# A change to a kernel

A Trainium2 kernel in Tile for eight cores. Each change is traced through the code before it is run; then its result is given, and at the end why.

## The inputs

From the reference program:

~~~python
D_MODEL = 1024
BATCH = 1
SEQ = 2048
DEPTH = 1
CONV_CH = D_MODEL // 2
CONV_K = 3
N_HEADS = 8
HEAD_DIM = 64
ATTN_W = N_HEADS * HEAD_DIM
Q_BLOCK = 128
IN_WIDTH = 3 * CONV_CH + 3 * ATTN_W + 2 * D_MODEL
N_EXPERTS = 16
N_GROUPS = 4
EXPERTS_PER_GROUP = N_EXPERTS // N_GROUPS
TOP_K = 2
EXPERT_FF = 512
MOE_BLOCK = 128
LN_EPS = 1e-5
DN_ALPHA = (2 * DEPTH) ** 0.25
DN_BETA = (8 * DEPTH) ** -0.25
kernel_name = 'hybrid_conv_stickbreak_groupmoe_deepnorm_adaln'
_drawn_inputs = setup_float32
def setup_float32(seed: int = 0) -> dict:
    key = jax.random.key(0)
    ks = jax.random.split(key, 20)
    nrm = lambda k, shape: jax.random.normal(k, shape, jnp.float32)
    col_scale = jnp.concatenate([
        jnp.ones((2 * CONV_CH,), jnp.float32), jnp.full((CONV_CH,), DN_BETA, jnp.float32),
        jnp.ones((2 * ATTN_W,), jnp.float32), jnp.full((ATTN_W,), DN_BETA, jnp.float32),
        jnp.ones((2 * D_MODEL,), jnp.float32)])
    return {
        'x': nrm(ks[0], (BATCH, SEQ, D_MODEL)),
        'c': nrm(ks[1], (BATCH, D_MODEL)),
        'w_ada': nrm(ks[2], (DEPTH, D_MODEL, 6 * D_MODEL)) * D_MODEL ** -0.5,
        'b_ada': 0.02 * nrm(ks[3], (DEPTH, 6 * D_MODEL)),
        'w_in': nrm(ks[4], (DEPTH, D_MODEL, IN_WIDTH)) * D_MODEL ** -0.5 * col_scale,
        'w_conv': nrm(ks[5], (DEPTH, CONV_K, CONV_CH)) * CONV_K ** -0.5,
        'w_a': nrm(ks[6], (DEPTH, CONV_CH, D_MODEL)) * CONV_CH ** -0.5,
        'w_b': nrm(ks[7], (DEPTH, ATTN_W, D_MODEL)) * ATTN_W ** -0.5,
        'w_o': nrm(ks[8], (DEPTH, D_MODEL, D_MODEL)) * D_MODEL ** -0.5 * DN_BETA,
        'ln1_g': 1.0 + 0.02 * nrm(ks[9], (DEPTH, D_MODEL)),
        'ln1_b': 0.02 * nrm(ks[10], (DEPTH, D_MODEL)),
        'w_router': nrm(ks[11], (D_MODEL, N_EXPERTS)) * D_MODEL ** -0.5,
        'b_router': 0.01 * nrm(ks[12], (N_EXPERTS,)),
        'w_gate': nrm(ks[13], (DEPTH, N_EXPERTS, D_MODEL, EXPERT_FF)) * D_MODEL ** -0.5,
        'w_up': nrm(ks[14], (DEPTH, N_EXPERTS, D_MODEL, EXPERT_FF)) * D_MODEL ** -0.5,
        'w_down': nrm(ks[15], (DEPTH, N_EXPERTS, EXPERT_FF, D_MODEL)) * EXPERT_FF ** -0.5 * DN_BETA,
        'ln2_g': 1.0 + 0.02 * nrm(ks[16], (DEPTH, D_MODEL)),
        'ln2_b': 0.02 * nrm(ks[17], (DEPTH, D_MODEL)),
    }
def setup_float32(seed=0):
    import zlib
    import numpy as np
    out = dict(_drawn_inputs(seed))
    spreads = {}
    factors = {}
    for name, (base, spread) in spreads.items():
        noise = np.random.default_rng([zlib.crc32(name.encode()), seed]).standard_normal(out[name].shape)
        drawn = base * np.exp(spread * noise) if base else spread * noise
        out[name] = __import__('jax').numpy.asarray(drawn.astype(out[name].dtype))
    for name, factor in factors.items():
        out[name] = (out[name] * factor).astype(out[name].dtype)
    return out
def setup_inputs():
    return {k: jnp.asarray(v).astype(jnp.bfloat16) for k, v in setup_float32(0).items()}
~~~

## The kernel

This version passes the check below.

~~~python
from contextlib import ExitStack
from concourse import mybir
import concourse.bass as bass
from concourse.masks import make_identity
AF = mybir.ActivationFunctionType
OP = mybir.AluOpType
F32, BF, I32, U32 = mybir.dt.float32, mybir.dt.bfloat16, mybir.dt.int32, mybir.dt.uint32
AX = mybir.AxisListType
G8 = [list(range(8))]
ALPHA = 2.0 ** 0.25
EPS = 1e-5
MAGIC = 12582912.0
NB = 11
NB0 = 8
def input_shard_spec():
    a8 = ("core_a", "core_b", "hbm")
    return {
        "w_conv": (None, None, a8),
        "w_gate": (None, None, None, "hbm"),
        "w_up": (None, None, None, "hbm"),
        "w_down": (None, None, "hbm", None),
    }
def kernel(tc, ins, outs):
    nc = tc.nc
    V, S, PE, GP, SY = nc.vector, nc.scalar, nc.tensor, nc.gpsimd, nc.sync
    out = outs[0]
    pid = nc.partition_id()
    par = pid % 2
    jv = pid // 2
    def bcast(dst, src, stream, **pat):
        with tc.collective(replica_groups=G8, shared_outs=[dst], sems=1, stream=stream) as cc:
            inc = cc.remote_dma_broadcast_einops(dst, src, remote_sem=cc.sems[0], **pat)
            cc.wait_inc(cc.sems[0], inc, acquire=[dst])
    chain = []
    def bulk(out, in_, eng=None, depth=2):
        d = (eng or SY).dma_start(out=out, in_=in_)
        if len(chain) >= depth:
            tc.add_manual_dep(d.ins, chain[-depth].ins.name, mybir.DependencyInfo(mybir.DependencyClass.Sync, mybir.DependencyReason.DATA), reason="pace bulk loads")
        chain.append(d)
        return d
    mod_d = nc.dram_tensor("mod_d", [32, 128], F32)
    U2 = [nc.dram_tensor(f"U2_{h}", [1024, 1024], BF) for h in range(2)]
    Yc = [nc.dram_tensor(f"Yc_{h}", [1024, 1024], BF) for h in range(2)]
    OG = [nc.dram_tensor(f"OG_{h}", [1024, 1024], BF) for h in range(2)]
    with ExitStack() as es:
        es.enter_context(tc.manual_schedule(engines={mybir.EngineType.PE}))
        P0 = es.enter_context(tc.tile_pool(name="P0", bufs=1))
        PS = es.enter_context(tc.tile_pool(name="PS", bufs=2, space=bass.MemoryType.PSUM))
        PX = es.enter_context(tc.tile_pool(name="PX", bufs=1))
        def px_(shape, dt, kb, name):
            return PX.tile(shape, dt, offset=int(round(kb * 1024)), name=name)
        def p0(shape, dt, name, bufs=1, tag=None):
            return P0.tile(shape, dt, tag=tag or name, bufs=bufs, name=name)
        def psA():
            return PS.tile([128, 1024], F32, tag="A", bufs=2, name="psA")
        def psB():
            return PS.tile([128, 512], F32, tag="B", bufs=4, name="psB")
        def psBh():
            return PS.tile([128, 1024], BF, tag="B", bufs=4, name="psBh")
        def warm(n):
            p = psB()
            for _ in range(n):
                PE.matmul(p[:], lhsT=ident[:], rhs=mask[:, 0, :], start=True, stop=True)
        xo = [p0([128, 1024], BF, f"xo{h}") for h in range(2)]
        for h in range(2):
            SY.dma_start(out=xo[h][:], in_=ins["x"][0][bass.ds(pid * 128 + 1024 * h, 128), :])
        sm_in = p0([30, 128], BF, "sm_in")
        S.dma_start(out=sm_in[0:8, :], in_=ins["c"][0].rearrange("(k p) -> k p", p=128))
        SY.dma_start(out=sm_in[8:14, :], in_=ins["b_ada"][0].rearrange("(s r p) -> r s p", r=8, p=128)[bass.ds(pid, 1)].rearrange("a s p -> (a s) p"))
        S.dma_start(out=sm_in[14:22, :], in_=ins["ln1_g"][0].rearrange("(k p) -> k p", p=128))
        S.dma_start(out=sm_in[22:30, :], in_=ins["ln1_b"][0].rearrange("(k p) -> k p", p=128))
        wcv = p0([128, 3], BF, "wcv")
        S.dma_start(out=wcv[0:64, :], in_=ins["w_conv"][0].rearrange("k c -> c k"))
        wada = px_([128, 8, 6, 128], BF, 32, "wada")
        wsrc = ins["w_ada"][0].rearrange("(k p) n -> p k n", p=128)
        win = ins["w_in"][0].rearrange("(k p) n -> p k n", p=128)
        wh = px_([128, 8, 6, 64], BF, 44, "wh")
        WB = [1536, 2048, 512, 2560, 1024, 0]
        def ld_ada(si):
            return SY.dma_start(out=wada[:, :, si, :], in_=wsrc[:, :, bass.ds(pid * 128 + 1024 * si, 128)])
        def ld_wh(si):
            return SY.dma_start(out=wh[:, :, si, :], in_=win[:, :, bass.ds(pid * 64 + WB[si], 64)])
        def after(d, i):
            tc.add_manual_dep(d.ins, i.ins.name, mybir.DependencyInfo(mybir.DependencyClass.Sync, mybir.DependencyReason.DATA), reason="order of loads")
        for si in range(2):
            ld_ada(si)
        for si in range(2):
            ld_wh(si)
        ident = p0([128, 128], BF, "ident")
        make_identity(nc, ident[:])
        identf = p0([128, 128], F32, "identf")
        V.tensor_copy(out=identf[:], in_=ident[:])
        tri8 = p0([128, 128], BF, "tri8")
        GP.memset(tri8[:], -8.0)
        GP.affine_select(out=tri8[:], in_=tri8[:], pattern=[[-1, 128]], compare_op=OP.is_ge, fill=0.0, base=0, channel_multiplier=1)
        one8 = p0([128, 128], BF, "one8")
        V.memset(one8[:], -8.0)
        mask = p0([128, 2, 512], BF, "mask")
        V.memset(mask[:], 1.0)
        GP.affine_select(out=mask[:], in_=mask[:], pattern=[[-128, 2], [1, 512]], compare_op=OP.is_gt, fill=0.0, base=0, channel_multiplier=-1)
        tris = p0([128, 128], BF, "tris")
        V.memset(tris[:], 1.0)
        GP.affine_select(out=tris[:], in_=tris[:], pattern=[[1, 128]], compare_op=OP.is_gt, fill=0.0, base=0, channel_multiplier=-1)
        ones = p0([128, 128], BF, "ones")
        V.memset(ones[:], 1.0)
        onef = p0([128, 128], F32, "onef")
        V.memset(onef[:], 1.0)
        selt = p0([128, 2, 128], BF, "selt")
        V.memset(selt[:], 0.0)
        for a in range(2):
            for half in range(2):
                GP.affine_select(out=selt[:, a, 64 * a:64 * a + 64], in_=selt[:, a, 64 * a:64 * a + 64], pattern=[[-1, 64]], compare_op=OP.not_equal, fill=1.0, base=-64 * half, channel_multiplier=1)
        iop = p0([128, 1], F32, "iop")
        GP.iota(iop[:], pattern=[[0, 1]], base=0, channel_multiplier=1, allow_small_or_imprecise_dtypes=True)
        iorow = p0([128, 128], BF, "iorow")
        GP.iota(iorow[:], pattern=[[1, 128]], base=1, channel_multiplier=0, allow_small_or_imprecise_dtypes=True)
        iob = p0([128, 8, NB], F32, "iob")
        GP.iota(iob[:], pattern=[[0, 8], [1, NB]], base=0, channel_multiplier=0, allow_small_or_imprecise_dtypes=True)
        iot1 = p0([128, 8, NB], F32, "iot1")
        GP.iota(iot1[:], pattern=[[128, 8], [0, NB]], base=0, channel_multiplier=0, allow_small_or_imprecise_dtypes=True)
        io16 = p0([128, 16], F32, "io16")
        GP.iota(io16[:], pattern=[[1, 16]], base=0, channel_multiplier=0, allow_small_or_imprecise_dtypes=True)
        mhalf = p0([128, 1], F32, "mhalf")
        V.memset(mhalf[:], -0.5)
        xT = [px_([128, 8, 8, 128], BF, 16 * h, f"xT{h}") for h in range(2)]
        xTo = [px_([128, 8, 128], BF, 50 + 2 * h, f"xTo{h}") for h in range(2)]
        def tr_x(h):
            p = psBh()
            for k in range(8):
                PE.transpose(p[:, 128 * k:128 * (k + 1)], xo[h][:, 128 * k:128 * (k + 1)], ident[:])
            return V.tensor_copy(out=xTo[h][:], in_=p[:].rearrange("p (k t) -> p k t", k=8))
        tr_x(0)
        bcast(xT[0][:], xTo[0][:], "x0", repeat="R p k t -> S p R k t")
        pc = psBh()
        PE.transpose(pc[:, 0:30], sm_in[:], ident[0:30, 0:30])
        smT = p0([128, 30], F32, "smT")
        V.tensor_copy(out=smT[:], in_=pc[:, 0:30])
        scf = p0([128, 8], F32, "scf")
        S.activation(scf[:], smT[:, 0:8], AF.Silu)
        sc2 = p0([128, 8, 2], BF, "sc2")
        V.tensor_copy(out=sc2[:, :, 0], in_=scf[:])
        V.tensor_tensor(out=sc2[:, :, 1], in0=scf[:], in1=sc2[:, :, 0], op=OP.subtract)
        def modsec(s0, n, dst, stream):
            pm = psB()
            for m in range(n):
                for k in range(8):
                    PE.matmul(pm[:, 2 * m:2 * m + 2], lhsT=wada[:, k, s0 + m, :], rhs=sc2[:, k, :], start=(k == 0), stop=(k == 7))
            mo = p0([128, n], F32, f"modo{s0}")
            pm3 = pm[:, 0:2 * n].rearrange("p (m a) -> p m a", a=2)
            V.tensor_tensor(out=mo[:], in0=pm3[:, :, 0], in1=smT[:, 8 + s0:8 + s0 + n], op=OP.add)
            i = V.tensor_tensor(out=mo[:], in0=pm3[:, :, 1], in1=mo[:], op=OP.add)
            bcast(dst[:], mo[:], stream, repeat="R p f -> S p R f")
            return i
        modA = p0([128, 8, 2], F32, "modA")
        modB = p0([128, 8, 4], F32, "modB")
        mi_ = modsec(0, 2, modA, "mod")
        for si in range(2, 6):
            after(ld_wh(si), mi_)
        xc1 = tr_x(1)
        after(xc1, mi_)
        bcast(xT[1][:], xTo[1][:], "x1", repeat="R p k t -> S p R k t")
        s1p = p0([128, 8], F32, "s1p")
        V.tensor_scalar(out=s1p[:], in0=modA[:, :, 1], scalar1=1.0, scalar2=None, op0=OP.add)
        wcf = p0([128, 3], F32, "wcf")
        V.tensor_copy(out=wcf[0:64, :], in_=wcv[0:64, :])
        uo = px_([128, 8, 2, 128], BF, 54, "uo")
        def mod_x(h):
            for k in range(8):
                i = (GP if h and k % 2 else V).tensor_scalar(out=xT[h][:, :, k, :], in0=xT[h][:, :, k, :], scalar1=s1p[:, k:k + 1], scalar2=modA[:, k, 0:1], op0=OP.mult, op1=OP.add)
            return i
        qd = p0([128, 2048], BF, "qd")
        kd = p0([128, 8, 128], BF, "kd")
        vs = p0([128, 16, 64], BF, "vs")
        catA = p0([128, 2048], BF, "catA")
        catC = p0([128, 2048], BF, "catC", tag="rT")
        vT = px_([128, 2048], BF, 90, "vT")
        hb = px_([128, 2050], F32, 94, "hb")
        ccs = px_([128, 512], F32, 102.125, "ccs")
        cbs = px_([128, 512], F32, 104.125, "cbs")
        acc = px_([128, 512], F32, 106.125, "acc")
        coo = px_([128, 512], BF, 108.125, "coo")
        V.memset(hb[0:64, 0:2], 0.0)
        LO = [127.25, 120.25, 109.25, 90]
        Ls = [None] * 4
        def pairs(t4):
            return [(jp, 256 if jp == 2 * t4 + 1 else 0, jp >= 2 * t4) for jp in range(2 * t4 + 2)]
        def Lview(t4, jp, o):
            return Ls[t4][:, 1024 * jp:1024 * jp + 2 * (512 - o)].rearrange("p (b n) -> p b n", b=2)
        def zmm(p, jp, t4, o, stop):
            for b in range(2):
                PE.matmul(p[:, 512 * b:512 * b + 512 - o], lhsT=kd[64 * b:64 * b + 64, jp, :], rhs=qd[64 * b:64 * b + 64, 512 * t4 + o:512 * (t4 + 1)], start=True, stop=stop)
        def pv2(p, o):
            return p[:].rearrange("p (b n) -> p b n", b=2)[:, :, 0:512 - o]
        zq = []
        def zpair():
            if not zq:
                return
            t4, jp, o, diag = zq.pop(0)
            if Ls[t4] is None:
                Ls[t4] = px_([128, 2048 * t4 + 1536], BF, LO[t4], f"L{t4}")
            p = psA()
            zmm(p, jp, t4, o, True)
            Lv = Lview(t4, jp, o)
            S.activation(Lv, pv2(p, o), AF.Softplus, scale=0.125)
            if diag:
                V.tensor_tensor(out=Lv, in0=Lv, in1=mask[:, :, 0:512 - o], op=OP.mult)
        def conv_pre(t4):
            hs = lambda o: hb[0:64, o + 512 * t4:o + 512 * (t4 + 1)]
            V.tensor_scalar(out=acc[0:64, :], in0=hs(2), scalar1=wcf[0:64, 2:3], scalar2=None, op0=OP.mult)
            V.scalar_tensor_tensor(out=acc[0:64, :], in0=hs(1), scalar=wcf[0:64, 1:2], in1=acc[0:64, :], op0=OP.mult, op1=OP.add)
            V.scalar_tensor_tensor(out=acc[0:64, :], in0=hs(0), scalar=wcf[0:64, 0:1], in1=acc[0:64, :], op0=OP.mult, op1=OP.add)
            GP.tensor_tensor(out=coo[0:64, :], in0=acc[0:64, :], in1=cbs[0:64, :], op=OP.mult)
        def vtr(t4):
            pv = psBh()
            for i in range(4):
                PE.transpose(pv[:, 64 * i:64 * (i + 1)], vT[64:128, 512 * t4 + 128 * i:512 * t4 + 128 * (i + 1)], ident[64:128, 64:128])
            V.tensor_copy(out=vs[:, 4 * t4:4 * t4 + 4, :], in_=pv[:, 0:256].rearrange("p (a b) -> p a b", a=4))
        def conv_post(t4):
            p = psB()
            PE.matmul(p[:], lhsT=selt[0:64, bass.ds(par, 1), :].rearrange("p a m -> p (a m)"), rhs=coo[0:64, :], start=True, stop=True)
            V.tensor_copy(out=catC[:, 512 * t4:512 * (t4 + 1)], in_=p[:])
        caC = p0([128, 4, 2, 128], BF, "caC")
        def a2a_conv(h):
            rc = p0([128, 8, 128], BF, "catr", bufs=2)
            bcast(rc[:], catC[:, 1024 * h:1024 * (h + 1)], "a2a", rearrange="R p (S i) -> S p R i")
            rc4 = rc[:].rearrange("p (r a) t -> p r a t", a=2)
            V.tensor_tensor(out=caC[:, :, h, :], in0=rc4[:, :, 0, :], in1=rc4[:, :, 1, :], op=OP.add)
        def proj(t4):
            h, r0 = t4 // 2, 4 * (t4 % 2)
            ts = slice(512 * t4, 512 * (t4 + 1))
            ps3 = []
            for m in range(3):
                p = psB()
                for k in range(8):
                    PE.matmul(p[:], lhsT=wh[:, k, 2 * m:2 * m + 2, :], rhs=xT[h][:, r0:r0 + 4, k, :], start=(k == 0), stop=(k == 7))
                    if k % 4 == 3:
                        zpair()
                ps3.append(p)
                if m == 0:
                    S.copy(out=qd[0:64, ts], in_=p[0:64, :])
                    V.tensor_copy(out=qd[64:128, ts], in_=p[0:64, :])
                    pk = p[64:128, :].rearrange("p (a b s) -> p a b s", a=2, b=2)
                    S.copy(out=kd[0:64, 2 * t4:2 * t4 + 2, :], in_=pk[:, :, 0, :])
                    V.tensor_copy(out=kd[64:128, 2 * t4:2 * t4 + 2, :], in_=pk[:, :, 1, :])
                    if t4 > 0:
                        vtr(t4 - 1)
                if m == 1:
                    S.copy(out=ccs[0:64, :], in_=p[0:64, :])
                    V.tensor_copy(out=vT[64:128, ts], in_=p[64:128, :])
                    if t4 > 0:
                        conv_post(t4 - 1)
                        if t4 == 2:
                            a2a_conv(0)
                if m == 2:
                    S.copy(out=cbs[0:64, :], in_=p[64:128, :])
                    V.tensor_tensor(out=hb[0:64, 2 + 512 * t4:2 + 512 * (t4 + 1)], in0=p[0:64, :], in1=ccs[0:64, :], op=OP.mult)
            conv_pre(t4)
            zq.extend((t4,) + q for q in pairs(t4))
        gab = p0([128, 16, 256], BF, "gab")
        def vrow(nm, name, kb=None):
            t = p0([128, 1024], BF, name) if kb is None else px_([128, 1024], BF, kb, name)
            bulk(t[:], ins[nm][0].partition_broadcast(128))
            return t
        wg2s = []
        def ld_gate(m2):
            wg2 = px_([128, 8, 256], BF, 32 + 4 * (m2 % 3), f"wg2_{m2}")
            bulk(wg2[:], win[:, :, 3072 + 256 * m2:3072 + 256 * (m2 + 1)])
            wg2s.append(wg2)
        def gate(m2):
            if m2 + 2 < 8:
                ld_gate(m2 + 2)
            wg2 = wg2s[m2]
            p = psB()
            for a in range(2):
                for k in range(8):
                    PE.matmul(p[:, 256 * a:256 * (a + 1)], lhsT=wg2[:, k, 128 * a:128 * (a + 1)], rhs=uo[:, k].rearrange("p h t -> p (h t)"), start=(k == 0), stop=(k == 7))
            V.tensor_copy(out=gab[:, 2 * m2:2 * m2 + 2, :], in_=p[:].rearrange("p (a n) -> p a n", a=2))
        mx0 = mod_x(0)
        for si in range(2, 6):
            after(ld_ada(si), mx0)
        warm(26)
        wr = p0([128, 8, 16], BF, "wr")
        after(bulk(wr[:], ins["w_router"][:, :].rearrange("(k p) n -> p k n", p=128)), mx0)
        brt = p0([128, 16], BF, "brt")
        after(bulk(brt[:], ins["b_router"][:].partition_broadcast(128)), mx0)
        wo = px_([128, 8, 1024], BF, 74, "wo")
        wosrc = ins["w_o"][0].rearrange("(k p) n -> p k n", p=128)
        bulk(wo[:, 0:4], wosrc[:, 0:4])
        bulk(wo[:, 4:8], wosrc[:, 4:8])
        proj(0)
        proj(1)
        modsec(2, 4, modB, "mod")
        for k in range(8):
            for h in range(2):
                GP.tensor_scalar(out=uo[:, k, h], in0=xTo[h][:, k, :], scalar1=s1p[:, k:k + 1], scalar2=modA[:, k, 0:1], op0=OP.mult, op1=OP.add)
        for m2 in range(2):
            ld_gate(m2)
        mod_x(1)
        proj(2)
        wab = px_([128, 2, 4, 1024], BF, 58, "wab")
        bulk(wab[:, 0], ins["w_a"][0].rearrange("(r p) n -> p r n", p=128))
        proj(3)
        vtr(3)
        mcs = p0([128, 4, 8], F32, "mcs")
        V.tensor_copy(out=mcs[:], in_=modB[:].rearrange("p r s -> p s r"))
        V.tensor_scalar(out=mcs[:, 0], in0=mcs[:, 0], scalar1=0.5, scalar2=None, op0=OP.mult)
        V.tensor_scalar(out=mcs[:, 2], in0=mcs[:, 2], scalar1=1.0, scalar2=None, op0=OP.add)
        mc = mcs[:].rearrange("p s r -> p (s r)")
        pmt = psB()
        PE.transpose(pmt[0:32, 0:128], mc, identf[:])
        modr = px_([32, 128], F32, 131, "modr")
        V.tensor_copy(out=modr[:], in_=pmt[0:32, 0:128])
        bulk(mod_d[:, :], modr[:])
        def brow(q, t):
            bulk(t[:], mod_d[q:q + 8, :].rearrange("q p -> (q p)").partition_broadcast(128))
            return t
        zpair()
        g2c = p0([128, 8], F32, "g2c")
        b2c = p0([128, 8], F32, "b2c")
        V.tensor_tensor(out=b2c[:], in0=mcs[:, 2], in1=smT[:, 22:30], op=OP.mult)
        V.tensor_tensor(out=b2c[:], in0=b2c[:], in1=mcs[:, 1], op=OP.add)
        V.tensor_tensor(out=g2c[:], in0=mcs[:, 2], in1=smT[:, 14:22], op=OP.mult)
        wr2 = p0([128, 8, 2, 16], F32, "wr2")
        V.tensor_tensor(out=wr2[:, :, 0, :], in0=wr[:], in1=g2c[:].unsqueeze(2).broadcast_to([128, 8, 16]), op=OP.mult)
        V.tensor_tensor(out=wr2[:, :, 1, :], in0=wr[:], in1=b2c[:].unsqueeze(2).broadcast_to([128, 8, 16]), op=OP.mult)
        cl = p0([128, 32], F32, "cl")
        for m2 in range(8):
            gate(m2)
            if m2 == 2:
                conv_post(3)
                a2a_conv(1)
            if m2 == 4:
                pcl = psB()
                for k in range(8):
                    PE.matmul(pcl[:, 0:32], lhsT=onef[:], rhs=wr2[:, k].rearrange("p a e -> p (a e)"), start=(k == 0), stop=(k == 7))
                V.tensor_copy(out=cl[:], in_=pcl[:, 0:32])
            zpair()
        bulk(wab[:, 1], ins["w_b"][0].rearrange("(r p) n -> p r n", p=128))
        g1r = brow(0, px_([128, 1024], F32, 52, "g1r"))
        sc2r = brow(16, px_([128, 1024], F32, 44, "sc2r"))
        l1g, l1b = vrow("ln1_g", "l1g"), vrow("ln1_b", "l1b")
        sh2r = brow(8, px_([128, 1024], F32, 40, "sh2r"))
        g2r = brow(24, p0([128, 1024], F32, "g2r"))
        G2 = p0([128, 1024], BF, "G2")
        B2 = p0([128, 1024], BF, "B2")
        GP.tensor_tensor(out=G2[:], in0=l1g[:], in1=sc2r[:], op=OP.mult)
        GP.tensor_tensor(out=sc2r[:], in0=l1b[:], in1=sc2r[:], op=OP.mult)
        GP.tensor_tensor(out=B2[:], in0=sc2r[:], in1=sh2r[:], op=OP.add)
        zt = p0([128, 256], BF, "zt")
        GP.memset(zt[:], 0.0)
        wgu = px_([128, 8, 4, 512], BF, 0, "wgu")
        for g in range(4):
            bulk(wgu[:, :, g, 0:256], ins["w_gate"][0][bass.ds(jv + 4 * g, 1)].rearrange("e (k p) f -> p (e k) f", p=128))
            bulk(wgu[:, :, g, 256:512], ins["w_up"][0][bass.ds(jv + 4 * g, 1)].rearrange("e (k p) f -> p (e k) f", p=128))
        def zero_y(h):
            for i in range(4):
                bulk(Yc[h][256 * i:256 * (i + 1), :].flatten().rearrange("(p q d) -> p q d", p=128, d=256), zt[:].unsqueeze(1).broadcast_to([128, 8, 256]))
        zero_y(0)
        th = gab
        def th_piece(i):
            S.activation(th[:, 2 * i:2 * i + 2], gab[:, 2 * i:2 * i + 2], AF.Tanh, scale=0.5)
        caA = [p0([128, 4, 128], BF, f"caA{h}") for h in range(2)]
        flat = [(t4, n) + q for t4 in range(4) for n, q in enumerate(pairs(t4)[::-1])]
        po_ = [None] * 4
        Sc_ = [None]
        at_ = {}
        def p2_front(i):
            t4, n, jp, o, diag = flat[i]
            if n == 0:
                po_[t4] = psB()
            p = psA()
            Lv = Lview(t4, jp, o)
            Sc = Sc_[0]
            zmm(p, jp, t4, o, False)
            T = p0([128, 512], BF, "ST", bufs=4)
            if n == 0:
                V.memset(T[:, 0:256], 0.0)
                V.tensor_copy(out=T[:, 256:512], in_=Lv[:, 1, :])
            else:
                V.tensor_tensor(out=T[:], in0=Sc[:], in1=Lv[:, 1, :], op=OP.add)
            PE.matmul(p[:, 0:512 - o], lhsT=tri8[:], rhs=Lv[:, 0, :], start=False, stop=False)
            PE.matmul(p[:, 512:1024 - o], lhsT=tri8[:], rhs=Lv[:, 1, :], start=False, stop=(n == 0))
            if n > 0:
                PE.matmul(p[:, 512:1024 - o], lhsT=one8[:], rhs=Sc[:, o:512], start=False, stop=True)
            PE.matmul(p[:, 0:512 - o], lhsT=one8[:], rhs=T[:, o:512], start=False, stop=True)
            if jp > 0:
                Sn = p0([128, 512], BF, "ST", bufs=4)
                if o:
                    V.tensor_copy(out=Sn[:, 0:o], in_=T[:, 0:o])
                V.tensor_tensor(out=Sn[:, o:512], in0=T[:, o:512], in1=Lv[:, 0, :], op=OP.add)
                Sc_[0] = Sn
            A = p0([128, 2, 512], BF, "At", bufs=3)
            Av = A[:, :, 0:512 - o]
            S.activation(Av, pv2(p, o), AF.Exp, scale=0.125)
            if diag:
                V.tensor_tensor(out=Av, in0=Av, in1=mask[:, :, 0:512 - o], op=OP.mult)
            at_[i] = A
        def p2_back(i):
            t4, n, jp, o, diag = flat[i]
            A, po, last = at_.pop(i), po_[t4], n == 2 * t4 + 1
            for b in range(2):
                PE.matmul(po[64 * b:64 * b + 64, o:512], lhsT=vs[:, 2 * jp + b, :], rhs=A[:, b, 0:512 - o], start=(n == 0), stop=last, skip_group_check=True)
            if last:
                pos_ = px_([128, 512], BF, 50, f"pos{t4}")
                V.tensor_copy(out=pos_[:], in_=po[:])
                return lambda: p2_sel(t4, pos_)
            return None
        def p2_sel(t4, pos_):
            p = psB()
            PE.matmul(p[:], lhsT=selt[:, bass.ds(par, 1), :].rearrange("p a m -> p (a m)"), rhs=pos_[:], start=True, stop=True)
            V.tensor_copy(out=catA[:, 512 * t4:512 * (t4 + 1)], in_=p[:])
            if t4 % 2:
                a2a_attn(t4 // 2)
        def a2a_attn(h):
            rc = p0([128, 8, 128], BF, "catr", bufs=2)
            bcast(rc[:], catA[:, 1024 * h:1024 * (h + 1)], "a2a", rearrange="R p (S i) -> S p R i")
            rc4 = rc[:].rearrange("p (r a) t -> p r a t", a=2)
            V.tensor_tensor(out=caA[h][:], in0=rc4[:, :, 0, :], in1=rc4[:, :, 1, :], op=OP.add)
        def conv_branch(d2):
            p = psB()
            for d in range(2):
                for r in range(4):
                    PE.matmul(p[:, 256 * d:256 * (d + 1)], lhsT=wab[:, 0, r, 128 * (2 * d2 + d):128 * (2 * d2 + d + 1)], rhs=caC[:, r].rearrange("p h t -> p (h t)"), start=(r == 0), stop=(r == 3))
            V.scalar_tensor_tensor(out=th[:, 2 * d2:2 * d2 + 2, :], in0=th[:, 2 * d2:2 * d2 + 2, :], scalar=1.0, in1=p[:].rearrange("p (d n) -> p d n", d=2), op0=OP.add, op1=OP.mult)
        x1 = [px_([128, 1024], F32, 32 + 4 * h, f"x1{h}") for h in range(2)]
        GA = [p0([128, 8, 16], F32, f"GA{h}") for h in range(2)]
        def norm_stats(r):
            st = p0([128, 2, 6], F32, "st", bufs=2)
            for i in range(2):
                V.bn_stats(out=st[:, i, :], in_=r[:, 512 * i:512 * (i + 1)])
            mv = p0([128, 2], F32, "mv", bufs=2)
            V.bn_aggr(out=mv[:], in_=st[:].rearrange("p a b -> p (a b)"))
            ve = p0([128, 1], F32, "ve", bufs=2)
            V.tensor_scalar(out=ve[:], in0=mv[:, 1:2], scalar1=EPS, scalar2=None, op0=OP.add)
            rs = p0([128, 1], F32, "rs", bufs=2)
            GP.tensor_tensor(out=rs[:], in0=ve[:], in1=mhalf[:], op=OP.pow)
            return mv, rs
        def merge(h):
            hsl = slice(128 * h, 128 * (h + 1))
            mg = px_([128, 8, 128], BF, 48, f"mg{h}")
            for a in range(2):
                p = psB()
                for d in range(4):
                    for r in range(4):
                        PE.matmul(p[:, 128 * d:128 * (d + 1)], lhsT=wab[:, 1, r, 512 * a + 128 * d:512 * a + 128 * (d + 1)], rhs=caA[h][:, r, :], start=(r == 0), stop=(r == 3))
                V.scalar_tensor_tensor(out=mg[:, 4 * a:4 * a + 4], in0=th[:, 8 + 4 * a:12 + 4 * a, hsl], scalar=1.0, in1=p[:].rearrange("p (d n) -> p d n", d=4), op0=OP.add, op1=OP.mult)
                V.tensor_tensor(out=mg[:, 4 * a:4 * a + 4], in0=mg[:, 4 * a:4 * a + 4], in1=th[:, 4 * a:4 * a + 4, hsl], op=OP.add)
            yield
            r = px_([128, 1024], F32, 40 + 4 * h, f"r{h}")
            for n in range(2):
                p = psB()
                for k in range(8):
                    PE.matmul(p[:], lhsT=mg[:, k, :], rhs=wo[:, k, 512 * n:512 * (n + 1)], start=(k == 0), stop=(k == 7))
                V.tensor_tensor(out=r[:, 512 * n:512 * (n + 1)], in0=p[:], in1=g1r[:, 512 * n:512 * (n + 1)], op=OP.mult)
                V.scalar_tensor_tensor(out=r[:, 512 * n:512 * (n + 1)], in0=xo[h][:, 512 * n:512 * (n + 1)], scalar=ALPHA, in1=r[:, 512 * n:512 * (n + 1)], op0=OP.mult, op1=OP.add)
                yield
            rT = p0([128, 8, 128], F32, "rT")
            for a in range(2):
                p = psB()
                for k in range(4):
                    PE.transpose(p[:, 128 * k:128 * (k + 1)], r[:, 128 * (4 * a + k):128 * (4 * a + k + 1)], identf[:])
                S.copy(out=rT[:, 4 * a:4 * a + 4], in_=p[:].rearrange("p (k t) -> p k t", k=4))
            yield
            pl_ = psB()
            for k in range(8):
                PE.matmul(pl_[:, 0:16], lhsT=rT[:, k, :], rhs=wr2[:, k, 0, :], start=(k == 0), stop=(k == 7))
            mv, rs = norm_stats(r)
            lg = p0([128, 16], F32, "lg", bufs=2)
            cm = p0([128, 16], F32, "cm", bufs=2)
            V.tensor_scalar(out=cm[:], in0=cl[:, 0:16], scalar1=mv[:, 0:1], scalar2=None, op0=OP.mult)
            V.tensor_tensor(out=lg[:], in0=pl_[:, 0:16], in1=cm[:], op=OP.subtract)
            V.scalar_tensor_tensor(out=lg[:], in0=lg[:], scalar=rs[:], in1=cl[:, 16:32], op0=OP.mult, op1=OP.add)
            af = p0([128, 16], F32, "af", bufs=2)
            S.activation(af[:], lg[:], AF.Tanh, scale=0.5)
            V.tensor_scalar(out=r[:], in0=r[:], scalar1=mv[:, 0:1], scalar2=rs[:], op0=OP.subtract, op1=OP.mult)
            u2 = px_([128, 1024], BF, 56, f"u2{h}")
            V.tensor_tensor(out=u2[:], in0=r[:], in1=G2[:], op=OP.mult)
            V.tensor_tensor(out=u2[:], in0=u2[:], in1=B2[:], op=OP.add)
            bcast(U2[h][:, :], u2[:], "u2", repeat="R p d -> S (R p) d")
            V.tensor_scalar(out=af[:], in0=af[:], scalar1=0.5, scalar2=0.5, op0=OP.mult, op1=OP.add)
            sel = p0([128, 16], F32, "sel", bufs=2)
            V.tensor_tensor(out=sel[:], in0=af[:], in1=brt[:], op=OP.add)
            s4 = sel[:].rearrange("p (g a b) -> p g a b", a=2, b=2)
            mx = p0([128, 4, 2], F32, "mx", bufs=2)
            mn = p0([128, 4, 2], F32, "mn", bufs=2)
            V.tensor_tensor(out=mx[:], in0=s4[:, :, :, 0], in1=s4[:, :, :, 1], op=OP.max)
            V.tensor_tensor(out=mn[:], in0=s4[:, :, :, 0], in1=s4[:, :, :, 1], op=OP.min)
            t1 = p0([128, 4, 4], F32, "t1", bufs=2)
            V.tensor_tensor(out=t1[:, :, 0], in0=mx[:, :, 0], in1=mx[:, :, 1], op=OP.max)
            V.tensor_tensor(out=t1[:, :, 1], in0=mx[:, :, 0], in1=mx[:, :, 1], op=OP.min)
            V.tensor_tensor(out=t1[:, :, 2], in0=mn[:, :, 0], in1=mn[:, :, 1], op=OP.max)
            V.tensor_tensor(out=t1[:, :, 3], in0=t1[:, :, 1], in1=t1[:, :, 2], op=OP.max)
            gs = p0([128, 8], F32, "gs", bufs=2)
            V.memset(gs[:, 4:8], -1e30)
            V.tensor_tensor(out=gs[:, 0:4], in0=t1[:, :, 0], in1=t1[:, :, 3], op=OP.add)
            g8 = p0([128, 8], F32, "g8", bufs=2)
            gi = p0([128, 8], U32, "gi", bufs=2)
            V.max(out=g8[:], in_=gs[:])
            V.max_index(out=gi[:], in_max=g8[:], in_values=gs[:])
            gf = p0([128, 1], F32, "gf", bufs=2)
            V.tensor_copy(out=gf[:], in_=gi[:, 0:1])
            pen = p0([128, 4], F32, "pen", bufs=2)
            V.tensor_scalar(out=pen[:], in0=io16[:, 0:4], scalar1=gf[:], scalar2=-1e30, op0=OP.not_equal, op1=OP.mult)
            ms = p0([128, 4, 4], F32, "ms", bufs=2)
            V.tensor_tensor(out=ms[:], in0=sel[:].rearrange("p (g j) -> p g j", j=4), in1=pen[:].unsqueeze(2).broadcast_to([128, 4, 4]), op=OP.add)
            msf = ms[:].rearrange("p g j -> p (g j)")
            m8 = p0([128, 8], F32, "m8", bufs=2)
            mi = p0([128, 8], U32, "mi", bufs=2)
            V.max(out=m8[:], in_=msf)
            V.max_index(out=mi[:], in_max=m8[:], in_values=msf)
            ef = p0([128, 2], F32, "ef", bufs=2)
            V.tensor_copy(out=ef[:], in_=mi[:, 0:2])
            o2 = p0([128, 16], F32, "o2", bufs=2)
            o1 = p0([128, 16], F32, "o1", bufs=2)
            V.tensor_scalar(out=o1[:], in0=io16[:], scalar1=ef[:, 0:1], scalar2=None, op0=OP.is_equal)
            V.scalar_tensor_tensor(out=o2[:], in0=io16[:], scalar=ef[:, 1:2], in1=o1[:], op0=OP.is_equal, op1=OP.add)
            gt = p0([128, 16], F32, "gt", bufs=2)
            sm = p0([128, 1], F32, "sm", bufs=2)
            V.tensor_tensor(out=gt[:], in0=o2[:], in1=af[:], op=OP.mult)
            V.tensor_reduce(out=sm[:], in_=gt[:], axis=AX.X, op=OP.add)
            V.reciprocal(out=sm[:], in_=sm[:])
            V.tensor_scalar(out=gt[:], in0=gt[:], scalar1=sm[:], scalar2=None, op0=OP.mult)
            bcast(GA[h][:], gt[:], "ga", repeat="R p e -> S p R e")
            GP.tensor_tensor(out=x1[h][:], in0=r[:], in1=l1g[:], op=OP.mult)
            GP.tensor_tensor(out=x1[h][:], in0=x1[h][:], in1=l1b[:], op=OP.add)
        def dispatch(h):
            def d(shape, dt, name):
                return p0(shape, dt, name, bufs=2)
            gl = d([128, 8, 4], F32, "gl")
            V.tensor_copy(out=gl[:].unsqueeze(3), in_=GA[h][:].rearrange("p r (g j) -> p r g j", j=4)[:, :, :, bass.ds(jv, 1)])
            m = d([128, 8, 4], F32, "m")
            mbf = d([128, 8, 4], BF, "mbf")
            V.tensor_scalar(out=mbf[:], in0=gl[:], scalar1=0.0, scalar2=None, op0=OP.is_gt)
            V.tensor_scalar(out=m[:], in0=gl[:], scalar1=0.0, scalar2=None, op0=OP.is_gt)
            pp = psB()
            mf = mbf[:].rearrange("p t g -> p (t g)")
            PE.matmul(pp[:, 32:64], lhsT=ones[:], rhs=mf, start=True, stop=True)
            PE.matmul(pp[:, 0:32], lhsT=tris[:], rhs=mf, start=True, stop=True)
            tot = d([128, 4, 8], F32, "tot")
            V.tensor_copy(out=tot[:], in_=pp[:, 32:64].rearrange("p (t g) -> p g t", g=4))
            cnt = d([128, 4], F32, "cnt")
            V.tensor_reduce(out=cnt[:], in_=tot[:], axis=AX.X, op=OP.add)
            cum = d([128, 4, 8], F32, "cum")
            V.tensor_tensor_scan(out=cum[:].rearrange("p g t -> p (g t)"), data0=onef[:, 0:32], data1=tot[:].rearrange("p g t -> p (g t)"), initial=0.0, op0=OP.mult, op1=OP.add)
            nbf = d([128, 5], F32, "nbf")
            V.memset(nbf[:, 0:1], 0.0)
            V.tensor_scalar(out=nbf[:, 1:5], in0=cnt[:], scalar1=63.5, scalar2=1.0 / 128, op0=OP.add, op1=OP.mult)
            V.tensor_scalar(out=nbf[:, 1:5], in0=nbf[:, 1:5], scalar1=MAGIC, scalar2=-MAGIC, op0=OP.add, op1=OP.add)
            V.tensor_tensor(out=cnt[:], in0=cnt[:], in1=cum[:, :, 7], op=OP.subtract)
            V.tensor_tensor(out=cum[:], in0=cum[:], in1=tot[:], op=OP.subtract)
            nbc = d([128, 5], F32, "nbc")
            V.tensor_tensor_scan(out=nbc[:], data0=onef[:, 0:5], data1=nbf[:], initial=0.0, op0=OP.mult, op1=OP.add)
            pos = d([128, 8, 4], F32, "pos")
            V.scalar_tensor_tensor(out=pos[:], in0=pp[:, 0:32].rearrange("p (t g) -> p t g", g=4), scalar=1.0, in1=cum[:].rearrange("p g t -> p t g"), op0=OP.add, op1=OP.add)
            off = d([128, 4], F32, "off")
            V.scalar_tensor_tensor(out=off[:], in0=nbc[:, 0:4], scalar=128.0, in1=cnt[:], op0=OP.mult, op1=OP.add)
            gtk = d([128, 8], F32, "gtk")
            V.tensor_reduce(out=gtk[:], in_=gl[:], axis=AX.X, op=OP.add)
            V.tensor_tensor(out=pos[:], in0=pos[:], in1=off[:].unsqueeze(1).broadcast_to([128, 8, 4]), op=OP.add)
            V.tensor_tensor(out=pos[:], in0=pos[:], in1=m[:], op=OP.mult)
            ptk = d([128, 8], F32, "ptk")
            V.tensor_reduce(out=ptk[:], in_=pos[:], axis=AX.X, op=OP.add)
            blk = d([128, 8], F32, "blk")
            V.tensor_scalar(out=blk[:], in0=ptk[:], scalar1=-64.5, scalar2=1.0 / 128, op0=OP.add, op1=OP.mult)
            V.tensor_scalar(out=blk[:], in0=blk[:], scalar1=MAGIC, scalar2=-MAGIC, op0=OP.add, op1=OP.add)
            low = d([128, 8], BF, "low")
            V.scalar_tensor_tensor(out=low[:], in0=blk[:], scalar=-128.0, in1=ptk[:], op0=OP.mult, op1=OP.add)
            eqh = d([128, 8, NB], F32, "eqh")
            V.tensor_tensor(out=eqh[:], in0=iob[:], in1=blk[:].unsqueeze(2).broadcast_to([128, 8, NB]), op=OP.is_equal)
            yield None
            eql = p0([128, 8, 128], BF, "eql", bufs=2, tag="catr")
            V.tensor_tensor(out=eql[:], in0=iorow[:].unsqueeze(1).broadcast_to([128, 8, 128]), in1=low[:].unsqueeze(2).broadcast_to([128, 8, 128]), op=OP.is_equal)
            rh = d([128, 8, 3, NB], BF, "rh")
            V.tensor_tensor(out=rh[:, :, 0, :], in0=eqh[:], in1=iot1[:], op=OP.mult)
            V.tensor_scalar(out=rh[:, :, 2, :], in0=eqh[:], scalar1=iop[:], scalar2=None, op0=OP.mult)
            V.tensor_tensor(out=rh[:, :, 1, :], in0=eqh[:], in1=gtk[:].unsqueeze(2).broadcast_to([128, 8, NB]), op=OP.mult)
            pix = psB()
            for t in range(8):
                PE.matmul(pix[:, 0:2 * NB], lhsT=eql[:, t, :], rhs=rh[:, t, 0:2].rearrange("p a b -> p (a b)"), start=(t == 0), stop=False, skip_group_check=True)
            for t in range(8):
                PE.matmul(pix[:, 0:NB], lhsT=eql[:, t, :], rhs=rh[:, t, 2, :], start=False, stop=(t == 7), skip_group_check=True)
            ixg = d([128, NB], U32, "ixg")
            V.tensor_copy(out=ixg[:], in_=pix[:, 0:NB])
            tg = d([128, NB], F32, "tg")
            V.tensor_copy(out=tg[:], in_=pix[:, NB:2 * NB])
            inv = d([128, NB], F32, "inv")
            ixs = d([128, NB], U32, "ixs")
            V.tensor_scalar(out=inv[:], in0=tg[:], scalar1=0.0, scalar2=8192.0, op0=OP.is_equal, op1=OP.mult)
            V.tensor_tensor(out=ixs[:], in0=pix[:, 0:NB], in1=inv[:], op=OP.add)
            eb = d([128, NB + 1], F32, "eb")
            V.tensor_scalar(out=eb[:, 0:NB], in0=iob[:, 0, :], scalar1=nbc[:, 1:2], scalar2=None, op0=OP.is_ge)
            for g in (2, 3):
                V.scalar_tensor_tensor(out=eb[:, 0:NB], in0=iob[:, 0, :], scalar=nbc[:, g:g + 1], in1=eb[:, 0:NB], op0=OP.is_ge, op1=OP.add)
            V.tensor_copy(out=eb[:, NB:NB + 1], in_=nbc[:, 4:5])
            ebi = d([128, NB + 1], I32, "ebi")
            V.tensor_copy(out=ebi[:], in_=eb[:])
            yield ixg, ixs, tg, ebi
        def expert_pipe(seq, tabs, kb, fill=None):
            Xs, XTs, hs, er, scat = {}, {}, {}, {}, {}
            def gather(i):
                h, b = seq[i]
                ixg = tabs[h][0]
                X = px_([128, 1024], BF, kb + 2 * (i % 4), f"X{h}_{b}")
                GP.indirect_dma_start(out=X[:], out_offset=None, in_=U2[h][:, :], in_offset=bass.IndirectOffsetOnAxis(ap=ixg[:, b:b + 1], axis=0))
                Xs[i] = X
            def tr(i):
                h, b = seq[i]
                ebi = tabs[h][3]
                er[i] = PE.value_load(ebi[0:1, b:b + 1], min_val=0, max_val=3)
                X = Xs.pop(i)
                pt = psBh()
                for k in range(8):
                    PE.transpose(pt[:, 128 * k:128 * (k + 1)], X[:, 128 * k:128 * (k + 1)], ident[:])
                XT = px_([128, 8, 128], BF, kb + 8 + 2 * (i % 3), f"XT{h}_{b}")
                S.copy(out=XT[:], in_=pt[:].rearrange("p (k t) -> p k t", k=8))
                XTs[i] = XT
            def gu(i, mid):
                h, b = seq[i]
                XT, e = XTs.pop(i), er[i]
                pg = psB()
                for k in range(8):
                    if k == 5:
                        mid()
                    PE.matmul(pg[:], lhsT=XT[:, k, :], rhs=wgu[:, k, bass.ds(e, 1), :].rearrange("p a f -> p (a f)"), start=(k == 0), stop=(k == 7))
                sg = px_([128, 256], BF, kb + 14 + 0.5 * (i % 2), f"sg{h}_{b}")
                S.activation(sg[:], pg[:, 0:256], AF.Silu)
                hh = px_([128, 256], BF, kb + 15 + 0.5 * (i % 2), f"hh{h}_{b}")
                V.tensor_tensor(out=hh[:], in0=sg[:], in1=pg[:, 256:512], op=OP.mult)
                hs[i] = hh
            def htr(i):
                h, b = seq[i]
                hh = hs.pop(i)
                ph = psBh()
                for k in range(2):
                    PE.transpose(ph[:, 128 * k:128 * (k + 1)], hh[:, 128 * k:128 * (k + 1)], ident[:])
                hT = px_([128, 2, 128], BF, 106 + 0.5 * (i % 2), f"hT{h}_{b}")
                V.tensor_copy(out=hT[:], in_=ph[:, 0:256].rearrange("p (k t) -> p k t", k=2))
                hs[i] = hT
            def down(i):
                h, b = seq[i]
                ixs, tk = tabs[h][1:3]
                hT, e = hs.pop(i), er[i]
                py = psA()
                for n in range(2):
                    for k in range(2):
                        PE.matmul(py[:, 512 * n:512 * (n + 1)], lhsT=hT[:, k, :], rhs=wd[:, k, bass.ds(e, 1), 512 * n:512 * (n + 1)].rearrange("p a f -> p (a f)"), start=(k == 0), stop=(k == 1))
                Y = px_([128, 1024], BF, 107 + 2 * (i % 3), f"Y{h}_{b}")
                S.mul(out=Y[:], in_=py[:], mul=tk[:, b:b + 1])
                d = GP.indirect_dma_start(out=Yc[h][:, :], out_offset=bass.IndirectOffsetOnAxis(ap=ixs[:, b:b + 1], axis=0), in_=Y[:], in_offset=None, bounds_check=1023, oob_is_err=False)
                for o in scat.setdefault(h, []):
                    tc.declare_no_dep(d.ins, o.ins, reason="blocks of a core pair hold different tokens")
                scat[h].append(d)
            n, issued = len(seq), 0
            for i in range(n):
                if i == 0:
                    while issued < min(3, n):
                        gather(issued)
                        issued += 1
                    tr(0)
                if i + 1 < n:
                    tr(i + 1)
                if i < 2 and fill:
                    fill(-1 - i)
                gu(i, (lambda: htr(i - 1)) if i else (lambda: None))
                if i:
                    down(i - 1)
                if fill:
                    fill(i)
                while issued < min(i + 4, n) and seq[issued][0] in tabs:
                    gather(issued)
                    issued += 1
            htr(n - 1)
            down(n - 1)
        def ret(h):
            rv = []
            for n in range(2):
                t = px_([128, 8, 512], BF, [58, 0][h] + 8 * n, f"rv{h}{n}")
                bcast(t[:], Yc[h][:, 512 * n:512 * (n + 1)], f"y{n}", rearrange="R (S i) d -> S i R d")
                rv.append(t)
            return rv
        def finish(h, rv):
            r2 = px_([128, 1024], F32, 40 + 4 * h, f"r2{h}")
            for n in range(2):
                p = psB()
                for r in range(8):
                    PE.matmul(p[:], lhsT=ident[:], rhs=rv[n][:, r, :], start=(r == 0), stop=(r == 7))
                V.tensor_tensor(out=r2[:, 512 * n:512 * (n + 1)], in0=p[:], in1=g2r[:, 512 * n:512 * (n + 1)], op=OP.mult)
                V.scalar_tensor_tensor(out=r2[:, 512 * n:512 * (n + 1)], in0=x1[h][:, 512 * n:512 * (n + 1)], scalar=ALPHA, in1=r2[:, 512 * n:512 * (n + 1)], op0=OP.mult, op1=OP.add)
            mv, rs = norm_stats(r2)
            ob = px_([128, 1024], BF, 56, f"ob{h}")
            V.tensor_scalar(out=ob[:], in0=r2[:], scalar1=mv[:, 0:1], scalar2=rs[:], op0=OP.subtract, op1=OP.mult)
            V.tensor_tensor(out=ob[:], in0=ob[:], in1=l2g[:], op=OP.mult)
            V.tensor_tensor(out=ob[:], in0=ob[:], in1=l2b[:], op=OP.add)
            og = px_([128, 8, 1024], BF, [74, 16][h], f"og{h}")
            bcast(og[:], ob[:], "o", repeat="R p d -> S p R d")
            SY.dma_start(out=out[0][1024 * h:1024 * (h + 1), :].rearrange("(r p) d -> p r d", p=128), in_=og[:])
        sel = None
        m0 = merge(0)
        d0 = dispatch(0)
        nxt = lambda g: next(g, None)
        for i in range(len(flat) + 1):
            if i < 8:
                th_piece(i)
            if i < len(flat):
                p2_front(i)
            if i > 0:
                s2 = p2_back(i - 1)
            if sel:
                sel()
            sel = s2 if i > 0 else None
            if i < 4:
                conv_branch(i)
            for _ in range({10: 1, 12: 2, 13: 1, 14: 2}.get(i, 0)):
                nxt(m0)
            if i == 13:
                wd = px_([128, 2, 4, 1024], BF, 117, "wd")
                for g in range(4):
                    bulk(wd[:, :, g, :], ins["w_down"][0][bass.ds(jv + 4 * g, 1)].rearrange("e (k p) f -> p (e k) f", p=128))
                l2g, l2b = vrow("ln2_g", "l2g", 113), vrow("ln2_b", "l2b", 115)
                zero_y(1)
        sel()
        next(d0)
        warm(12)
        m1 = merge(1)
        nxt(m1)
        tabs = {0: next(d0)}
        for _ in range(3):
            nxt(m1)
        d1 = dispatch(1)
        rvs = {}
        def fill(i):
            if i == -1:
                nxt(m1)
                nxt(m1)
            elif i == 3:
                next(d1)
            elif i == 5:
                tabs[1] = next(d1)
            elif i == NB0:
                nblk = nc.values_load(tabs[0][3][0:1, NB:NB + 1], min_val=0, max_val=NB)
                with tc.If(nblk > NB0):
                    expert_pipe([(0, b) for b in range(NB0, NB)], tabs, 58)
                rvs[0] = ret(0)
            elif i == 2 * NB0 - 5:
                finish(0, rvs[0])
        expert_pipe([(h, b) for h in range(2) for b in range(NB0)], tabs, 90, fill)
        nblk = nc.values_load(tabs[1][3][0:1, NB:NB + 1], min_val=0, max_val=NB)
        with tc.If(nblk > NB0):
            expert_pipe([(1, b) for b in range(NB0, NB)], tabs, 90)
        warm(30)
        rvs[1] = ret(1)
        finish(1, rvs[1])
~~~

## The check

Each version is built for the chip and then run in the instruction-level simulator with its race detector on. The run must end, and the outputs must be finite and agree with the reference within bounds. A version can fail by a data race, a semaphore race, a deadlock, NaN or inf, wrong values, a read of memory that it has not written, or a refusal by the build. The simulator fills memory that was never written with NaN and refuses most reads of bytes that still belong to an earlier tile. Tile gives a tile its slot at its first write; tiles of one tag take their slots in the order in which the code first writes them, while other ready work may be reordered; a deadlock over slots is found when the kernel is built.

## Change 1, to the kernel above

~~~diff
--- before.py
+++ after.py
@@ -1,6 +1,7 @@
 from contextlib import ExitStack
 from concourse import mybir
 import concourse.bass as bass
+from concourse.libnrt import PhysicalAddress, get_dma_mask_from_physical, logical_to_physical_core_id
 from concourse.masks import make_identity
 AF = mybir.ActivationFunctionType
 OP = mybir.AluOpType
@@ -31,6 +32,22 @@
         with tc.collective(replica_groups=G8, shared_outs=[dst], sems=1, stream=stream) as cc:
             inc = cc.remote_dma_broadcast_einops(dst, src, remote_sem=cc.sems[0], **pat)
             cc.wait_inc(cc.sems[0], inc, acquire=[dst])
+    def to_rank0(dst, src, stream, arrived):
+        with tc.collective(replica_groups=G8, shared_outs=[dst[:]], sems=1, stream=stream) as cc:
+            for arm in tc.SwitchCoreId([mybir.EngineType.Pool, mybir.EngineType.SP], n=256):
+                first = arm.logical - arm.logical % 8
+                def phys(r):
+                    return logical_to_physical_core_id(first + r, arm.node_id_4)
+                def mask(r):
+                    return get_dma_mask_from_physical(phys(r), phys(0))
+                rank = arm.logical % 8
+                if rank == 0:
+                    cc.wait_entry_barrier(synchronizes=[dst[:]])
+                    cc.wait_inc(cc.sems[0], sum(mask(r).bit_count() for r in range(1, 8)), acquire=[dst[:]])
+                    arrived()
+                else:
+                    pa = PhysicalAddress.from_phys(phys(0), node_id=arm.node_id_4)
+                    cc.remote_dma(dst[:, rank, :], src, remote_sem=cc.sems[0], pid=pa.pnc, routing_id=pa.rid, dma_engine_mask=mask(rank))
     chain = []
     def bulk(out, in_, eng=None, depth=2):
         d = (eng or SY).dma_start(out=out, in_=in_)
@@ -692,8 +709,13 @@
             V.tensor_tensor(out=ob[:], in0=ob[:], in1=l2g[:], op=OP.mult)
             V.tensor_tensor(out=ob[:], in0=ob[:], in1=l2b[:], op=OP.add)
             og = px_([128, 8, 1024], BF, [74, 16][h], f"og{h}")
-            bcast(og[:], ob[:], "o", repeat="R p d -> S p R d")
-            SY.dma_start(out=out[0][1024 * h:1024 * (h + 1), :].rearrange("(r p) d -> p r d", p=128), in_=og[:])
+            dst = out[0][1024 * h:1024 * (h + 1), :].rearrange("(r p) d -> p r d", p=128)
+            if h == 0:
+                bcast(og[:], ob[:], "o", repeat="R p d -> S p R d")
+                SY.dma_start(out=dst, in_=og[:])
+            else:
+                SY.dma_start(out=dst[:, 0, :], in_=ob[:])
+                to_rank0(og, ob[:], "o", lambda: SY.dma_start(out=dst[:, 1:8, :], in_=og[:, 1:8, :]))
         sel = None
         m0 = merge(0)
         d0 = dispatch(0)
~~~

### Trace

1. The diff, hunk by hunk.
- Imports: three names from `concourse.libnrt`: `PhysicalAddress`, `get_dma_mask_from_physical`, `logical_to_physical_core_id`. No memory is touched.
- `to_rank0(dst, src, stream, arrived)`: a collective with one semaphore over `G8`, a switch over core ids on Pool and SP, a wait arm for rank 0 and a send arm for ranks 1 to 7.
- `finish`: the DRAM view is named `dst`; h = 0 keeps `bcast` plus the full store; h = 1 stores `ob` to `dst[:, 0, :]` directly, then calls `to_rank0(og, ob[:], "o", ...)`, whose callback stores `og[:, 1:8, :]`. No tile, tag or bank is added.

2. Names. Inside `to_rank0`, `dst` is the tile `og`, so `dst[:]` and `dst[:, rank, :]` index a tile. Inside `finish`, `dst` is the DRAM view, and the lambda closes over that one. Can the two be confused? No: the lambda is defined in `finish` and takes no argument. `arrived()` is called only where `rank == 0`. `og` is bound per call of `finish`, and the lambda is used before the call returns.

3. Shapes and engines. `ob` is `[128, 1024]` BF; `og[:, rank, :]` is `[128, 1024]` BF. For rank 1 the send goes to bytes 2048 to 4095 of the `og` row; for rank 4, 8192 to 10239; for rank 7, 14336 to 16383. The last equals the end of a 16 KiB row. The store `dst[:, 1:8, :]` is `[128, 7, 1024]` on both sides. Its outermost dimension is the partition, and its last dimension is contiguous. No cast occurs, since `ob`, `og` and the passing store into `out` already agree in dtype, so SP is a legal issuer of this plain store: the Trainium skill's DMA page ties casts and accumulation to GpSimd and gives simple loads and stores to Sync.

4. Row placement. `xo[h]` is loaded from `pid * 128 + 1024 * h`, so core r owns rows 1024 + 128r of half 1. `dst` splits rows as `(r p)`, so slot r of `dst` is that block. On rank 0, `dst[:, 0, :]` from `ob` gives rows 1024 to 1151, and slots 1 to 7 carry ranks 1 to 7. All eight blocks of half 1 are then present on rank 0 in the order the broadcast gave.

5. Unwritten reads. Slot 0 of `og` is never written in h = 1. Is it read? `og[:, 1:8, :]` is the only read, so no. `acquire=[dst[:]]` names slot 0 but moves no bytes.

6. What occupies bytes 16 to 32 KiB before? `og` for h = 1 has offset 16 and 16 KiB, lying over `wgu` (0 to 32 KiB). `rv` for h = 1 is 0 to 16 KiB, two tiles of 8 × 512 × 2 = 8 KiB. `r2` is 44 to 48, `x1` 36 to 40, `ob` 56 to 58: none overlaps `og`.
A remote sender could in principle write while rank 0 still reads `wgu`. Sender r has `ob` only after `ret(1)`, where it waits for rank 0's share of `Yc[1]`. Rank 0 sends that share only after its scatters into `Yc[1]`, which follow every `gu` that reads `wgu`, the conditional pipe included. So sender r's data depends on rank 0's last `wgu` read through a chain of completions. Besides that, `shared_outs=[dst[:]]` declares the region to the collective's entry barrier.

7. Entry barrier. Rank 0 calls `cc.wait_entry_barrier(synchronizes=[dst[:]])`; the other arms call only `cc.remote_dma`. Do the senders go without a barrier? `bcast` also has no explicit wait, only a send call and `wait_inc`, so a send call may carry it; rank 0 makes no send, which fits its explicit wait. The body of `remote_dma` is left out. The data chain in step 6 covers the memory hazard either way.

8. Semaphore counts. Rank 0 waits for `sum(mask(r).bit_count() for r in range(1, 8))`: seven terms. Rank r sends with `dma_engine_mask=mask(rank)`, and `mask(r)` is the same function of `phys(r)` and `phys(0)` on both sides. If each mask held 16 bits, the wait would be 112 and the arrivals 7 × 16 = 112. The Trainium skill's DMA page says each participating engine's last descriptor posts a strongly ordered +1, which fits one count per mask bit; how the remote form fills its engines is in an unseen line. One semaphore shared by several DMAs can pass early when an intermediate value is awaited, but here the wait is for the total of all seven, so no partial fill satisfies it.

9. The arms of ranks 1 to 7 call no `wait_inc` on that semaphore, and no increment is sent to them. The only target is `phys(0)`, so nothing is left pending there. Stream `"o"` was used by `finish(0)`, where rank 0 waited for the full broadcast. Could an h = 1 increment meet the h = 0 wait? `finish(0)` precedes this one in program order on the same stream, and the second collective starts with an entry barrier in which rank 0 takes part. No third collective follows on `"o"`, so differing counts across arms have no later reader.

10. Engines in the switch. The list holds Pool and SP; the callback issues on SP, and SP is listed. Which queue `remote_dma` and `wait_inc` use is not printed. `arrived()` follows `wait_inc(..., acquire=[dst[:]])`, and its source is `og`, so Tile orders the SP store after the acquire. The store outside the switch, `dst[:, 0, :]`, touches DRAM rows disjoint from the callback's and reads `ob`, as does the remote send: two reads do not conflict. `ob` is not overwritten afterwards.

11. Deadlock. Every rank reaches the collective unconditionally after `rvs[1] = ret(1)`; `tc.If` closed earlier. Senders do not wait for rank 0's data, and rank 0 waits only for senders. There is no cycle. Crossbar transposes are absent, so the DMA page's transpose and remote-write hang does not arise.

12. Outputs on other ranks. On ranks 1 to 7 rows 1152 to 2047 of `out` are not written, and rows 1024 to 1151 receive that rank's own `ob`. If the check reads every core's `out`, this yields unwritten bytes. Were `out` one shared buffer, eight cores would write `dst[:, 0, :]` with different data. Does the text show which output is read? It does not; `out = outs[0]` carries no shard marking, and `input_shard_spec` covers only inputs. The change directs the whole half to rank 0 deliberately and lets the others write a stray block, which fits private outputs with rank 0 read. This stays an open point.

13. Weighing. The riskiest new access is the seven remote writes into `og` on rank 0; `cc.wait_inc` with the full sum orders the store behind them, and the `ret(1)` data chain orders them after `wgu`. Counts, rows and shapes agree. The residual risks are first a check that reads every rank's output, which would show NaN in rows 1152 and up, and second unseen behaviour of `remote_dma` inside a switch. The printed lines show no certain fault, so a pass is forecast.

Verdict before the run: it passes the check (chance of passing: 66 in 100).

### Result

The version passed the check.

## Why change 1 passed

A near version read memory that it had not written, or went out of bounds:

~~~text
concourse.bass_interp.WorkerFailure: Worker process crashed during simulation: 2 (exit code 1), 3 (exit code 1), 4 (exit code 1), 5 (exit code 1), 6 (exit code 1), 7 (exit code 1), 8 (exit code 1)
Worker 2 raised RuntimeError: Attempt to read data for sbuf tensor og1_3094 (id: 410) accessed memory that's potentially conflicting with
- wgu_887 (line 67, id: 87)
(The other workers' errors are in this exception's `raised`, and on stderr.)
~~~

From that version to this one:

~~~diff
--- before.py
+++ after.py
@@ -33,7 +33,7 @@
             inc = cc.remote_dma_broadcast_einops(dst, src, remote_sem=cc.sems[0], **pat)
             cc.wait_inc(cc.sems[0], inc, acquire=[dst])
-    def to_rank0(dst, src, stream):
+    def to_rank0(dst, src, stream, arrived):
         with tc.collective(replica_groups=G8, shared_outs=[dst[:]], sems=1, stream=stream) as cc:
-            for arm in tc.SwitchCoreId([mybir.EngineType.Pool], n=256):
+            for arm in tc.SwitchCoreId([mybir.EngineType.Pool, mybir.EngineType.SP], n=256):
                 first = arm.logical - arm.logical % 8
                 def phys(r):
@@ -45,4 +45,5 @@
                     cc.wait_entry_barrier(synchronizes=[dst[:]])
                     cc.wait_inc(cc.sems[0], sum(mask(r).bit_count() for r in range(1, 8)), acquire=[dst[:]])
+                    arrived()
                 else:
                     pa = PhysicalAddress.from_phys(phys(0), node_id=arm.node_id_4)
@@ -714,7 +715,6 @@
                 SY.dma_start(out=dst, in_=og[:])
             else:
-                to_rank0(og, ob[:], "o")
                 SY.dma_start(out=dst[:, 0, :], in_=ob[:])
-                SY.dma_start(out=dst[:, 1:8, :], in_=og[:, 1:8, :])
+                to_rank0(og, ob[:], "o", lambda: SY.dma_start(out=dst[:, 1:8, :], in_=og[:, 1:8, :]))
         sel = None
         m0 = merge(0)
~~~

The version could most easily break at the SP store that reads `og[:, 1:8, :]`. Only rank 0 receives those slots. On ranks 1 to 7 no write goes to `og` of half 1, whose bytes 16 to 32 KiB were last held by `wgu`.

In the near version that store stood after the join, so every core ran it. Workers 2 to 8 crashed, and worker 2's message names `og1_3094` conflicting with `wgu_887`: an unreceived tile read over the older tile's bytes. Seven crashed workers fit the seven sending ranks, if workers count from 1.

The passing version hands the store over as `arrived`, called only under `if rank == 0:` after `cc.wait_inc(..., acquire=[dst[:]])`, and adds `mybir.EngineType.SP` to the switch, since the store issues on SP. `wait_inc` itself holds no engine; the acquire makes the later read of `og` wait for this arm's count, the sum over ranks 1 to 7. On the other ranks only `dst[:, 0, :]` is stored, from their own `ob`.

The deciding rule, that most reads of bytes still belonging to an earlier tile are refused, comes from the check's text and the message. That rank 0's output suffices follows from the pass; the comparison is not printed.

On a chip. No chip run of this version is shown, and a pass in the simulator leaves that open.

The trace in hindsight. Step 2 decided it: `arrived()` is "called only where `rank == 0`"; with step 5 on slot 0 and step 10 on the acquire, the real risk is closed, though step 5 does not spell out the other ranks.

Step 9 is loose once and errs once. It says "where rank 0 waited for the full broadcast". In `bcast` every core announces and acquires the count, 16 by push, and `wait_inc` executes nothing; later accesses wait, here the store of `og`. It also says that differing counts across arms "have no later reader": the end of the kernel waits for every announced count, and this is harmless because the join pads the arms that announce less up to the largest.

Step 7 on the barrier and step 8 on "If each mask held 16 bits" rested on unprinted bodies, as marked; step 8's 7 × 16 = 112 is conditional.

The pass settles step 12's doubt for this check: rows 1152 to 2047 left unwritten on the other ranks are accepted.

To carry over. When an all-to-all broadcast becomes a send to one rank, check that every read of those bytes of the receive buffer that the other ranks do not write themselves sits in the receiving rank's arm, after the acquire; the other ranks' copies may still hold older tiles.
